# A change to a kernel

A Trainium2 kernel in Tile. Each change is traced through the code before it is run; then its result is given, and at the end why.

## The inputs

From the reference program:

~~~python
D_MODEL = 1024
BATCH = 1
SEQ = 1024
DEPTH = 2
GRID_W = 64
CTX_LEN = 256
HEAD_DIM = 64
SWA_HEADS = 6
SWA_KV_HEADS = 2
WINDOW = 128
GLB_HEADS = 6
GLB_KV_HEADS = 2
MLA_HEADS = 4
MLA_NOPE_DIM = 64
MLA_ROPE_DIM = 32
MLA_V_DIM = 64
MLA_Q_RANK = 256
MLA_KV_RANK = 128
MIX_WIDTH = (SWA_HEADS + GLB_HEADS) * HEAD_DIM + MLA_HEADS * MLA_V_DIM
BLOCK = 128
ROPE_THETA = 10000.0
N_EXPERTS = 16
N_GROUPS = 4
EXPERTS_PER_GROUP = N_EXPERTS // N_GROUPS
TOPK_GROUPS = 1
GROUP_SCORE_TOPK = 2
TOP_K = 2
D_EXPERT = 512
D_SHARED = 512
MOE_BLOCK = 128
EPS = 1e-6
NEG_INF = -1e30
IN_SPLIT_SIZES = (SWA_HEADS * HEAD_DIM, SWA_KV_HEADS * HEAD_DIM, SWA_KV_HEADS * HEAD_DIM,
                  GLB_HEADS * HEAD_DIM, GLB_KV_HEADS * HEAD_DIM, GLB_KV_HEADS * HEAD_DIM,
                  MLA_Q_RANK, MLA_KV_RANK, MLA_ROPE_DIM)
IN_WIDTH = sum(IN_SPLIT_SIZES)
IN_SPLIT_POINTS = tuple(int(p) for p in np.cumsum(IN_SPLIT_SIZES)[:-1])
_drawn_inputs = setup_inputs
def setup_inputs(seed: int = 0) -> dict:
    key = jax.random.key(seed)
    ks = jax.random.split(key, 26)
    L, D, E = DEPTH, D_MODEL, N_EXPERTS
    def nrm(k, shape, s):
        return jax.random.normal(k, shape, jnp.float32) * s
    return {
        "x": nrm(ks[0], (BATCH, SEQ, D), 1.0),
        "c": nrm(ks[1], (BATCH, D), 1.0),
        "ctx": nrm(ks[2], (BATCH, CTX_LEN, D), 1.0),
        "c_ctx": nrm(ks[3], (D,), 1.0),
        "w_mod": nrm(ks[4], (L, D, 6 * D), 0.5 * D ** -0.5),
        "b_mod": nrm(ks[5], (L, 6 * D), 0.02),
        "norm_mix_g": 1.0 + nrm(ks[6], (L, D), 0.1),
        "norm_ffn_g": 1.0 + nrm(ks[7], (L, D), 0.1),
        "w_in": nrm(ks[8], (L, D, IN_WIDTH), D ** -0.5),
        "w_out": nrm(ks[9], (L, MIX_WIDTH, D), MIX_WIDTH ** -0.5),
        "swa_sink": nrm(ks[10], (L, SWA_HEADS), 0.5),
        "glb_q_gain": 1.0 + nrm(ks[11], (L, HEAD_DIM), 0.1),
        "glb_k_gain": 1.0 + nrm(ks[12], (L, HEAD_DIM), 0.1),
        "mla_q_gain": 1.0 + nrm(ks[13], (L, MLA_Q_RANK), 0.1),
        "mla_w_uq": nrm(ks[14], (L, MLA_Q_RANK, MLA_HEADS * (MLA_NOPE_DIM + MLA_ROPE_DIM)), MLA_Q_RANK ** -0.5),
        "mla_kv_gain": 1.0 + nrm(ks[15], (L, MLA_KV_RANK), 0.1),
        "mla_w_ukv": nrm(ks[16], (L, MLA_KV_RANK, MLA_HEADS * (MLA_NOPE_DIM + MLA_V_DIM)), MLA_KV_RANK ** -0.5),
        "router_w": nrm(ks[17], (D, E), D ** -0.5),
        "router_bias": nrm(ks[18], (E,), 0.01),
        "exp_w_gate": nrm(ks[19], (L, E, D, D_EXPERT), D ** -0.5),
        "exp_w_up": nrm(ks[20], (L, E, D, D_EXPERT), D ** -0.5),
        "exp_w_down": nrm(ks[21], (L, E, D_EXPERT, D), D_EXPERT ** -0.5),
        "shr_w_gate": nrm(ks[22], (L, D, D_SHARED), D ** -0.5),
        "shr_w_up": nrm(ks[23], (L, D, D_SHARED), D ** -0.5),
        "shr_w_down": nrm(ks[24], (L, D_SHARED, D), D_SHARED ** -0.5),
        "final_norm_g": 1.0 + nrm(ks[25], (D,), 0.1),
    }
def setup_inputs(seed=0):
    import zlib
    import numpy as np
    out = dict(_drawn_inputs(seed))
    spreads = {}
    factors = {'swa_sink': 8.0, 'glb_q_gain': 5.028, 'glb_k_gain': 6.778, 'mla_q_gain': 4.125}
    for name, (base, spread) in spreads.items():
        noise = np.random.default_rng([zlib.crc32(name.encode()), seed]).standard_normal(out[name].shape)
        drawn = base * np.exp(spread * noise) if base else spread * noise
        out[name] = __import__('jax').numpy.asarray(drawn.astype(out[name].dtype))
    for name, factor in factors.items():
        out[name] = (out[name] * factor).astype(out[name].dtype)
    return out
~~~

## The kernel

This version passes the check below. Parts that the changes do not touch are left out, as marked.

~~~python
from contextlib import ExitStack
import numpy as np
import concourse.bass as bass
import concourse.tile as tile
from concourse import mybir
F32 = mybir.dt.float32
F32R = mybir.dt.float32r
BF16 = mybir.dt.bfloat16
I32 = mybir.dt.int32
AF = mybir.ActivationFunctionType
OP = mybir.AluOpType
AX = mybir.AxisListType
ET = mybir.EngineType
PSUM = bass.MemoryType.PSUM
DRAM = bass.MemoryType.DRAM
P = 128
D = 1024
KD = D // P
DEPTH = 2
NB = 10
NCB = 2
T = NB * P
CTX = NCB * P
E = 16
CAP = 256
OVF = 18
NSLOT = E * CAP + OVF * P
IN_W = 1696
GRP = ((0, 448), (448, 896), (896, 1280), (1280, 1696))
EPS = 1e-6
# ... lines 31 to 36 stand in the diff
for _n, _w in _CONST:
    COFF[_n] = (_o, _o + _w)
    _o += _w
CW = _o
def host_consts():
    c = {}
    i = np.arange(128)
    c["ident"] = np.eye(128)
    c["tri"] = (i[:, None] < i[None, :]) * 1.0
    sel = np.zeros((128, 2))
    for j in range(4):
        sel[32 * j, 0] = 1.0
        sel[32 * j + 1, 1] = 1.0
    c["sel"] = sel
    m = np.zeros((128, 3, 128))
    m[:, 0] = np.where(i[None, :] >= i[:, None], 0.0, NEG)
    m[:, 2] = np.where(i[None, :] <= i[:, None], 0.0, NEG)
    c["mask"] = np.concatenate([np.zeros((128, CTX)), m.reshape(128, 384)], axis=1)
    c["tok"] = i[:, None] + 128.0 * np.arange(NB)[None, :]
    c["iota"] = np.tile(np.arange(E), (128, 1))
    c["key16"] = np.tile(E - np.arange(E), (128, 1))
    c["key4"] = np.tile(4 - np.arange(4), (128, 1))
    c["lev"] = np.tile(128.0 * np.arange(8), (128, 1))
    c["blk"] = np.tile(np.arange(OVF), (128, 1))
    t = np.arange(1024).reshape(8, 128).T
    for d in (64, 32):
# ... lines 63 to 74 left out
class Net:
    def __init__(self, tc, I, out, dbg=None):
        self.tc, self.nc, self.I, self.out, self.dbg = tc, tc.nc, I, out, dbg or {}
        self.es = ExitStack()
    def pool(self, es, name, bufs=1, space=None):
        kw = {} if space is None else {"space": space}
        if space is None or space == PSUM:
            kw["reuse_waits"] = "tile"
        return es.enter_context(self.tc.tile_pool(name=name, bufs=bufs, **kw))
    def t(self, pool, tag, shape, dt=F32, bufs=None):
        kw = {} if bufs is None else {"bufs": bufs}
        return pool.tile(list(shape), dt, name=tag, tag=tag, **kw)
    def split(self, hi, lo, src):
        self.nc.scalar.copy(hi, src)
        self.nc.vector.tensor_tensor(lo, src, hi.bitcast(F32), op=OP.subtract)
    def mm3(self, ps, ah, al, bh, bl, start, stop):
        mm = self.nc.tensor.matmul
        mm(ps, ah, bh, start=start, stop=False)
        mm(ps, ah, bl, start=False, stop=False)
        mm(ps, al, bh, start=False, stop=stop)
    def rinv(self, pool, ss, n, w=1, tag="ri"):
        nc = self.nc
        ms = self.t(pool, tag + "m", [P, w])
        nc.vector.tensor_scalar(ms[:], ss, 1.0 / n, EPS, op0=OP.mult, op1=OP.add)
        r = self.t(pool, tag, [P, w])
        nc.gpsimd.tensor_tensor(r[:], ms[:], self.mhalf[:, 0:1].to_broadcast([P, w]), op=OP.pow)
        return r
    def const(self, pool, first, last):
        a, b = COFF[first][0], COFF[last][1]
        t = self.t(pool, "c_" + first, [P, b - a])
        self.nc.sync.dma_start(t[:], self.I["consts"][:, a:b])
# ... lines 106 to 109 left out
    def setup(self):
        nc, I = self.nc, self.I
        es = self.es
        self.cp = self.pool(es, "consts")
        self.dr = self.pool(es, "scratch", space=DRAM)
        cp = self.cp
        self.c = {}
        self.const(cp, "ident", "ident")
        tes = ExitStack()
        tp = self.pool(tes, "once")
        c2 = self.const(tp, "tri", "sel")
        self.ident = self.c["ident"]
# ... lines 122 to 133 left out
        craw = self.t(tp, "craw", [P, 2, KD])
        nc.scalar.dma_start(craw[:, 0], I["c"].rearrange("o (k p) -> p (o k)", p=P))
        nc.scalar.dma_start(craw[:, 1], I["c_ctx"].rearrange("(k p) -> p k", p=P))
# ... lines 137 to 139 left out
        rraw = self.t(tp, "rraw", [P, KD, E])
        nc.scalar.dma_start(rraw[:], I["router_w"].rearrange("(k p) e -> p k e", p=P))
        self.split(self.rw[:, :, 0:E], self.rw[:, :, E:2 * E], rraw[:])
        tes.close()
        self.rb = self.t(cp, "rb", [P, E])
        nc.scalar.dma_start(self.rb[:], I["router_bias"].partition_broadcast(P))
        self.mod = [[self.dr.tile([2, D], F32, name=f"mod{l}_{s}", tag=f"mod{l}_{s}") for s in range(6)]
                    for l in range(DEPTH)]
        d = lambda n, s, dt=F32: self.dr.tile(s, dt, name=n, tag=n)
        self.ys = d("ys", [NSLOT, D])
        self.h2 = d("h2", [T, D])
        self.S = []
        for l in range(DEPTH):
            self.S.append(dict(
                q=d(f"q{l}", [2, 6, P, T]), k=d(f"k{l}", [2, 2, P, T]),
                v=d(f"v{l}", [8, P, NB, P]), mq=d(f"mq{l}", [2, 4, 96, T]), mk=d(f"mk{l}", [2, 4, 96, T]),
                x=[d(f"x{l}_{b}", [P, D], F32) for b in range(NB)],
                h2=self.h2, xs=[d(f"xs{l}_{b}", [P, D], F32) for b in range(NB)],
                ys=self.ys, tok=d(f"tok{l}", [NSLOT, 1], F32)))
    def mods(self, pool, ps, l, c0, W, bufs=2, q=None):
        for f in self.mod_steps(pool, ps, l, c0, W, bufs, q):
            f()
    def mod_steps(self, pool, ps, l, c0, W, bufs, q):
        nc, I = self.nc, self.I
        q = q or nc.scalar
        st = {}
        def load():
            w = st["w"] = self.t(pool, "wmod", [P, KD, W], bufs=bufs)
            src = I["w_mod"][l, :, c0:c0 + W].rearrange("(k p) n -> p k n", p=P)
            nc.sync.dma_start(w[:, 0:4], src[:, 0:4])
            nc.sync.dma_start(w[:, 4:8], src[:, 4:8])
        def first():
            m = st["m"] = ps(self, "m1", [P, 512])
            for k in range(KD):
                j = 32 * (k % 4)
                nc.tensor.matmul(m[j:j + 32, 0:W], self.scT[:, k, :], st["w"][:, k, :], start=(k < 4), stop=(k >= 4))
        def parts():
            hl = st["hl"] = self.t(pool, "mhl", [P, 2, W], F32R, bufs=1)
            self.split(hl[:, 0], hl[:, 1], st["m"][:, 0:W])
        def fold():
            m2 = st["m2"] = ps(self, "m2", [P, 512])
            hl = st["hl"]
            nc.tensor.matmul(m2[0:2, 0:W], self.sel[:], hl[:, 0], start=True, stop=False)
            nc.tensor.matmul(m2[0:2, 0:W], self.sel[:], hl[:, 1], start=False, stop=True)
        def rows():
            row = self.t(pool, "mrow", [2, 3, W], bufs=1)
            q.dma_start(row[:, 0], I["b_mod"][l, c0:c0 + W].partition_broadcast(2))
            seg, at = divmod(c0, D)
            if seg in (1, 4):
                g = I["norm_mix_g" if seg == 1 else "norm_ffn_g"][l, at:at + W]
                q.dma_start(row[:, 2], g.partition_broadcast(2))
            nc.vector.tensor_tensor(row[:, 1], st["m2"][0:2, 0:W], row[:, 0], op=OP.add)
            if seg in (1, 4):
                nc.vector.scalar_tensor_tensor(row[:, 1], row[:, 1], 1.0, row[:, 2], op0=OP.add, op1=OP.mult)
            q.dma_start(self.mod[l][seg][:, at:at + W], row[:, 1])
        return [load, first, parts, fold, rows]
    def mrow(self, pool, tag, l, seg, s, bufs=1):
        t = self.t(pool, tag, [P, D], bufs=bufs)
        self.nc.scalar.dma_start(t[:], self.mod[l][seg][s, :].partition_broadcast(P))
        return t
    def norm_mod(self, pool, x, A, B, bufs=1):
        nc = self.nc
        junk = self.t(pool, "h", [P, D], bufs=bufs)
        ss = self.t(pool, "ss", [P, 1], bufs=2)
        nc.scalar.activation(junk[:], x, AF.Square, accum_out=ss[:])
        r = self.rinv(pool, ss[:], D)
        nc.vector.scalar_tensor_tensor(junk[:], x, r[:], A, op0=OP.mult, op1=OP.mult)
        nc.vector.tensor_tensor(junk[:], junk[:], B, op=OP.add)
        return junk
    def transp8(self, hT, h, ps):
        nc = self.nc
        for g in range(2):
            tp = ps(self, "tp", [P, 4, P])
            for j in range(4):
                k = 4 * g + j
                nc.tensor.transpose(tp[:, j], h[:, k * P:(k + 1) * P], self.ident)
            self.split(hT[:, 0, 4 * g:4 * g + 4], hT[:, 1, 4 * g:4 * g + 4], tp[:])
    def combine(self, pool, l, b, gate, tag="h", bufs=2):
        nc, S = self.nc, self.S[l]
        x = self.t(pool, "x", [P, D], bufs=bufs - 1)
        nc.sync.dma_start(x[:], S["xs"][b])
        y = []
        for j in range(2):
            y.append(self.t(pool, tag, [P, D], bufs=bufs))
            nc.gpsimd.indirect_dma_start(
                out=y[j][:], out_offset=None, in_=S["ys"][:, :],
# ... lines 226 to 228 left out
        nc.vector.scalar_tensor_tensor(a[:], a[:], self.wts[:, b, 1:2], y[0][:], op0=OP.mult, op1=OP.add)
        nc.vector.tensor_tensor(a[:], a[:], gate, op=OP.mult)
        nc.vector.tensor_tensor(x[:], x[:], a[:], op=OP.add)
# ... lines 232 to 242 left out
        nc.vector.tensor_tensor(out, src, cb, op=OP.mult)
        nc.vector.tensor_tensor(out, out, tmp, op=OP.add)
    def qkv(self, l):
        nc, I, tc = self.nc, self.I, self.tc
        S = self.S[l]
        es = ExitStack()
        with es:
            wp = self.pool(es, "qkvw")
# ... lines 251 to 260 left out
            rp = self.pool(es, "qkvr")
            hp = self.pool(es, "qkvh")
            wh, wl = {}, {}
            for g, (a, b) in enumerate(GRP):
                for kh in range(2):
                    w = b - a
                    raw = self.t(rp, "raw", [P, 4, 448], bufs=2)
# ... lines 268 to 273 left out
            raw = self.t(rp, "raw", [P, 4, 448], bufs=2)
# ... lines 275 to 277 left out
            raw = self.t(rp, "raw", [P, 4, 448], bufs=2)
            raw = raw[:].rearrange("p a b -> p (a b)")[:, 0:512]
# ... lines 280 to 299 left out
            def front(b):
# ... lines 301 to 307 left out
                if l == 0:
                    x = self.t(hp, "x", [P, D], bufs=1)
                    src = I["x"][0, (b - NCB) * P:(b - NCB + 1) * P] if lat else I["ctx"][0, b * P:(b + 1) * P]
# ... lines 311 to 316 left out
            def trans(h):
                hT = self.t(hp, "hT", [P, 2, KD, P], F32R, bufs=2)
                self.transp8(hT, h, ps)
                return hT
            hT = trans(front(0))
            for b in range(NB):
# ... lines 323 to 325 left out
                if b + 1 < NB:
                    hT = trans(h)
# ... lines 328 to 341 left out
    def block_qkv(self, hp, ps, l, b, pg, uq, ukv, gq, gm, gt, tables):
        nc, S = self.nc, self.S[l]
# ... lines 344 to 406 left out
        tp = ps(self, "aux", [P, 4, P])
# ... lines 408 to 431 left out
        def pairs(name, srcs):
            n = len(srcs)
            HT = self.t(hp, "sT", [P, 2, 4, P], F32R, bufs=2)
            tp = ps(self, "aux", [P, 4, P])
# ... lines 436 to 449 left out
        for name, M in (("mq", MQ), ("mk", MK)):
# ... lines 451 to 453 left out
            tp = ps(self, "aux", [P, 4, P])
# ... lines 455 to 459 left out
    def attention(self, l, yT, extra):
        nc, I = self.nc, self.I
        S = self.S[l]
        es = ExitStack()
        with es:
# ... lines 465 to 486 left out
            with self.tc.manual_schedule(engines={ET.PE, ET.Activation, ET.DVE, ET.Pool}):
                todo = []
                lag = []
                for n in range(len(units) + 3):
# ... lines 491 to 499 left out
                    for i in range(parts):
                        if i == min(LAG, parts - 1) and n >= 1:
                            left = todo[done:]
                            todo = left + lag
# ... lines 504 to 512 left out
                    todo = todo[done:]
# ... lines 514 to 548 left out
    def load_head(self, ap, l, h, old):
        nc, S = self.nc, self.S[l]
        L = dict(old) if old else {}
        if h < 12:
            g = h // 6
            kv = (h % 6) // 3
            if h % 3 == 0:
# ... lines 556 to 560 left out
                V = self.t(ap, "V", [P, NB, P], F32R, bufs=2)
# ... lines 562 to 569 left out
        else:
# ... lines 571 to 577 left out
            V = self.t(ap, "V", [P, NB, P], F32R, bufs=2)
# ... lines 579 to 581 left out
    def softmax(self, ap, pp, l, h, qb, L, Pd, sk):
# ... lines 583 to 596 left out
        def score(dst, a, b):
            mm = nc.tensor.matmul
            if mla:
                self.mm3(dst, Q[0:96, 0, qs], Q[0:96, 1, qs], K[0:96, 0, a:b], K[0:96, 1, a:b], True, True)
            else:
                mm(dst, Q[:, 0, qs], K[:, 0, a:b], start=True, stop=False)
                mm(dst, Q[0:64, 0, qs], K[0:64, 1, a:b], start=False, stop=True)
        w = CTX + nl
        def swa_score():
# ... lines 606 to 615 left out
            if qb == NCB:
# ... lines 617 to 620 left out
            for i, (a, b, m) in enumerate(mk):
                nc.vector.tensor_tensor_reduce(sm[:, a:b], pl[:, a:b], mask[:, m:m + b - a], -1.0, init,
                                               OP.add, OP.min, st[:, i:i + 1])
# ... lines 624 to 660 left out
        def norm():
            st, p = d["st"], d["p"]
            tot = st[:, 4:5]
            if nl and not swa:
                tot = st[:, 10:11]
                nc.gpsimd.tensor_tensor(tot, st[:, 4:5], st[:, 5:6], op=OP.add)
            nc.vector.reciprocal(st[:, 11:12], tot)
            nc.gpsimd.tensor_tensor(p[:, 0:w], p[:, 0:w], st[:, 11:12].to_broadcast([P, w]), op=OP.mult)
        return {"sl": sl, "sc": sc, "mx": mx, "exp": exp, "norm": norm}
    def pv(self, ap, pp, yT, h, r, L, Pd):
        nc = self.nc
        V = L["V"]
        q0, q1 = r
        nq = q1 - q0
        lat = q0 >= NCB
        swa = h < 6
        tiles = [(kb, q0, q1) for kb in range(NCB)]
        if lat:
            for kb in range(NCB, NB):
# ... lines 680 to 683 left out
                if a < b:
                    tiles.append((kb, a, b))
        st = {}
        def trans(i):
            kb, a, b = tiles[i]
            tp = st["tp", i] = self.t(pp, "tp", [P, 4, P], bufs=2)
            for qb in range(a, b):
                p, k0 = Pd[qb]
                c = kb * P if kb < NCB else CTX + kb * P - k0
                nc.tensor.transpose(tp[:, qb - a], p[:, c:c + P], self.ident)
        def split(i):
            kb, a, b = tiles[i]
            pt = st[i] = self.t(ap, "pt", [P, 2, 4, P], F32R, bufs=4)
            n = b - a
            self.split(pt[:, 0, 0:n], pt[:, 1, 0:n], st["tp", i][:, 0:n])
        def prod(i):
# ... lines 700 to 709 left out
            if i == len(tiles) - 1:
# ... lines 711 to 715 left out
                nc.gpsimd.tensor_tensor(yT[z:z + 64, h // 2, q0 * P:q1 * P], yt[:, 0, 0:w], yt[:, 1, 0:w], op=OP.add)
        def pv(i):
            self.prods.append(lambda: prod(i))
            if len(self.prods) > 2:
                self.prods.pop(0)()
        return [dict(t=lambda i=i: trans(i), split=lambda i=i: split(i), pv=lambda i=i: pv(i))
                for i in range(len(tiles))]
    def wout(self, l, yT):
        nc, I = self.nc, self.I
        S = self.S[l]
        last = l == DEPTH - 1
        es = ExitStack()
        with es:
            wp = self.pool(es, "wo")
            pp = self.pool(es, "wop", space=PSUM)
            rp = self.pool(es, "wor")
            PSB = {"tp": 2, "o": 2, "lg": 2}
            ps = lambda s, tag, shape: s.t(pp, tag, shape, bufs=PSB[tag])
            w = {}
            for k in range(4):
                raw = self.t(rp, "raw", [P, 2, D], bufs=3)
                nc.sync.dma_start(raw[:], I["w_out"][l, k * 256:(k + 1) * 256].rearrange("(k p) n -> p k n", p=P))
                w[k] = self.t(wp, f"wo{k}", [P, 2, 2, D], F32R)
                self.split(w[k][:, 0], w[k][:, 1], raw[:])
            for b in range(NCB if last else 0, NB):
                lat = b >= NCB
                s = 0 if lat else 1
                if b in (0, NCB):
                    gate = self.mrow(wp, "gate", l, 2, s)
                    A = self.mrow(wp, "A", l, 4, s)
                    B = self.mrow(wp, "B", l, 3, s)
                x = self.t(rp, "x", [P, D], bufs=2)
                if l == 0:
                    src = I["x"][0, (b - NCB) * P:(b - NCB + 1) * P] if lat else I["ctx"][0, b * P:(b + 1) * P]
                else:
                    src = S["x"][b]
                nc.scalar.dma_start(x[:], src)
                yh = self.t(rp, "yh", [P, 2, KD, P], F32R, bufs=2)
                self.split(yh[:, 0], yh[:, 1], yT[:, :, b * P:(b + 1) * P])
                g = self.t(rp, "g", [P, D], bufs=1)
                for n in range(2):
                    o = ps(self, "o", [P, 512])
                    c = slice(n * 512, (n + 1) * 512)
# ... lines 759 to 761 left out
                    nc.vector.tensor_tensor(g[:, c], o[:], gate[:, c], op=OP.mult)
                nc.gpsimd.tensor_tensor(x[:], x[:], g[:], op=OP.add)
                nc.sync.dma_start(S["x"][b], x[:])
                h = self.norm_mod(rp, x[:], A[:], B[:], bufs=2)
                nc.sync.dma_start(S["h2"][b * P:(b + 1) * P, :], h[:])
                hT = self.t(rp, "hT", [P, 2, KD, P], F32R, bufs=2)
                self.transp8(hT, h, ps)
                lg = ps(self, "lg", [P, 2 * E])
                for k in range(KD):
                    nc.tensor.matmul(lg[:], hT[:, 0, k], self.rw[:, k], start=(k == 0), stop=False)
                    nc.tensor.matmul(lg[:, 0:E], hT[:, 1, k], self.rw[:, k, 0:E], start=False, stop=(k == KD - 1))
                t16 = self.t(rp, "t16", [P, 2, E], bufs=2)
                nc.scalar.copy(t16[:, 0], lg[:, E:2 * E])
                nc.vector.tensor_tensor(t16[:, 1], lg[:, 0:E], t16[:, 0], op=OP.add)
                nc.scalar.activation(self.sc[:, b], t16[:, 1], AF.Sigmoid)
            if last:
                nc.vector.memset(self.sc[:, 0:NCB], 0.5)
    def route(self, l, rt, ps):
        nc = self.nc
        S = self.S[l]
        V, G = nc.vector, nc.gpsimd
        b0 = NCB if l == DEPTH - 1 else 0
        nb = NB - b0
        self.const(rt, "tok", "blk")
        c = self.c
        sc = self.sc[:, b0:NB]
        T3 = lambda tag, *s: self.t(rt, tag, [P, *s])
        tt, ts = V.tensor_tensor, V.tensor_scalar
        red = lambda o, i, op: V.tensor_reduce(o, i, axis=AX.X, op=op)
# ... lines 791 to 803 stand in the diff
            red(m[:], v, OP.max)
            tt(o, v, bc(m, n), op=OP.is_equal)
            tt(o, o, row(key, n), op=OP.mult)
            red(m[:], o, OP.max)
            tt(o, o, bc(m, n), op=OP.is_equal)
        g1 = T3("g1", nb, 4)
        first_max(g1[:], gs[:], c["key4"], 4)
        gb = g1[:].rearrange("p b (g o) -> p b g o", o=1).to_broadcast([P, nb, 4, 4])
        mb = T3("mb", nb, E)
        mb4 = mb[:].rearrange("p b (g i) -> p b g i", i=4)
        tt(mb4, bi[:].rearrange("p b (g i) -> p b g i", i=4), gb, op=OP.mult)
        pen = T3("pen", nb, 4)
        ts(pen[:], g1[:], 1.0, 1e30, op0=OP.subtract, op1=OP.mult)
        tt(mb4, mb4, pen[:].rearrange("p b (g o) -> p b g o", o=1).to_broadcast([P, nb, 4, 4]), op=OP.add)
        oh = [T3(f"oh{j}", nb, E) for j in range(2)]
        first_max(oh[0][:], mb[:], c["key16"], E)
        V.scalar_tensor_tensor(mb[:], oh[0][:], -3e30, mb[:], op0=OP.mult, op1=OP.add)
        first_max(oh[1][:], mb[:], c["key16"], E)
        tmp = T3("tmp", nb, E)
        w = [T3(f"w{j}", nb) for j in range(2)]
        for j in range(2):
            tt(tmp[:], sc, oh[j][:], op=OP.mult)
            red(w[j][:], tmp[:], OP.add)
        tt(m[:], w[0][:], w[1][:], op=OP.add)
        V.reciprocal(m[:], m[:])
        for j in range(2):
# ... lines 830 to 835 stand in the diff
        nc.tensor.matmul(p2[:], self.oneb[:], A[:], start=True, stop=True)
        rk = T3("rk", nb, E)
        V.tensor_copy(rk[:], p1[:])
        cum = T3("cum", nb + 1, E)
        V.memset(cum[:, 0], 0.0)
        for b in range(nb):
            tt(cum[:, b + 1], p2[:, b], cum[:, b], op=OP.add)
        tt(rk[:], rk[:], cum[:, 0:nb], op=OP.add)
        cnt = cum[:, nb]
        ov = T3("ov", E)
        ts(ov[:], cnt, float(CAP), None, op0=OP.subtract)
        lv = T3("lv", E, 8)
        tt(lv[:], ov[:, :, None].to_broadcast([P, E, 8]),
           c["lev"].rearrange("p (o j) -> p o j", o=1).to_broadcast([P, E, 8]), op=OP.is_gt)
        nbk = T3("nbk", 2, E)
        red(nbk[:, 0], lv[:], OP.add)
        cur = nbk[:, 0]
        nx = T3("pf", 4, E)
        for i, s in enumerate((1, 2, 4, 8)):
            V.tensor_copy(nx[:, i, 0:s], cur[:, 0:s])
            tt(nx[:, i, s:], cur[:, s:], cur[:, 0:E - s], op=OP.add)
            cur = nx[:, i]
# ... lines 858 to 868 stand in the diff
        fl = T3("fl", E)
        ts(fl[:], cnt, float(P), None, op0=OP.is_gt)
        self.flag = self.t(self.rtp, "flag", [P, E + 1], I32)
        V.tensor_copy(self.flag[:, 0:E], fl[:])
        V.tensor_copy(self.flag[:, E:E + 1], end[:, E - 1:E])
        q = [T3(f"q{j}", nb) for j in range(6)]
        sf = T3("sf", nb, 2)
        for j in range(2):
            for src, dst in ((rk[:], q[0]), (row(c["iota"], E), q[1]), (row(base[:], E), q[2])):
                tt(tmp[:], oh[j][:], src, op=OP.mult)
                red(dst[:], tmp[:], OP.add)
            ts(q[3][:], q[0][:], float(CAP), None, op0=OP.is_ge)
            ts(q[4][:], q[1][:], float(CAP), None, op0=OP.mult)
            tt(q[5][:], q[4][:], q[0][:], op=OP.add)
            ts(q[2][:], q[2][:], float(P), float(E * CAP - CAP), op0=OP.mult, op1=OP.add)
            tt(q[2][:], q[2][:], q[4][:], op=OP.subtract)
            tt(q[2][:], q[2][:], q[3][:], op=OP.mult)
# ... lines 886 to 892 stand in the diff
            for j in range(2):
# ... lines 894 to 908 stand in the diff
                nc.sync.dma_start(r[:, m], src[m][i * 256:(i + 1) * 256, :].rearrange("(k p) n -> p k n", p=P))
# ... lines 910 to 927 stand in the diff
    def act(self, hp, g):
        a = self.t(hp, "a", [P, 512], bufs=2)
        self.nc.scalar.activation(a[:], g[0][:], AF.Silu)
        self.nc.vector.tensor_tensor(a[:], g[1][:], a[:], op=OP.mult)
        return a
    def actT(self, hp, ps, a):
        tp = ps(self, "tp", [P, 4, P])
        for k in range(4):
            self.nc.tensor.transpose(tp[:, k], a[:, k * P:(k + 1) * P], self.ident)
        aT = self.t(hp, "aT", [P, 2, 4, P], F32R, bufs=2)
        self.split(aT[:, 0], aT[:, 1], tp[:])
        return aT
    def y_out(self, hp, o, dst):
# ... lines 941 to 947 stand in the diff
        last = l == DEPTH - 1
        b0 = NCB if last else 0
        es = ExitStack()
# ... lines 951 to 1048 stand in the diff
        ge = self.t(hp, "ovg", [P, 1], I32, bufs=1)
        nc.vector.tensor_copy(ge[:], self.gidx[:, ds(i + 2 * E, 1)])
# ... lines 1051 to 1064 stand in the diff
        es = ExitStack()
        with es:
            fp = self.pool(es, "fin")
            gate = self.mrow(fp, "gate", DEPTH - 1, 5, 0)
            fg = self.t(fp, "fg", [P, D])
            nc.scalar.dma_start(fg[:], I["final_norm_g"].partition_broadcast(P))
            for b in range(NCB, NB):
                x = self.combine(fp, DEPTH - 1, b, gate[:], "y", 4)
                o = self.t(fp, "o", [P, D], bufs=2)
                ss = self.t(fp, "ss", [P, 1], bufs=2)
                nc.scalar.activation(o[:], x[:], AF.Square, accum_out=ss[:])
                r = self.rinv(fp, ss[:], D)
                nc.vector.scalar_tensor_tensor(o[:], x[:], r[:], fg[:], op0=OP.mult, op1=OP.mult)
                nc.scalar.dma_start(self.out[0, (b - NCB) * P:(b - NCB + 1) * P, :], o[:])
    def run(self, upto=99):
        with self.es:
            self.setup()
            self.rtp = self.pool(self.es, "rtp")
            self.sc = self.t(self.rtp, "sc", [P, NB, E])
            self.wts = self.t(self.rtp, "wts", [P, NB, 2])
            self.slot = self.t(self.rtp, "slot", [P, NB, 2], I32)
            n = 0
            for l in range(DEPTH):
                self.qkv(l)
                n += 1
                if n >= upto:
                    return
                yes = ExitStack()
                with yes:
# ... lines 1094 to 1096 left out
                    def extra(es, pp, l=l):
                        if l:
                            return []
                        mp = self.pool(es, "modw")
                        psm = lambda s, tag, shape: s.t(pp, "tp", shape, bufs=2)
                        todo = [(0, i) for i in range(8, 24)] + [(1, i) for i in range(24)]
                        return [self.mod_steps(mp, psm, l, i * 256, 256, 1, nc.sync) for l, i in todo]
# ... lines 1104 to 1116 left out
_INS = ["x", "c", "ctx", "c_ctx", "w_mod", "b_mod", "norm_mix_g", "norm_ffn_g", "w_in", "w_out", "swa_sink",
        "glb_q_gain", "glb_k_gain", "mla_q_gain", "mla_w_uq", "mla_kv_gain", "mla_w_ukv", "router_w", "router_bias",
        "exp_w_gate", "exp_w_up", "exp_w_down", "shr_w_gate", "shr_w_up", "shr_w_down", "final_norm_g"]
def kernel(**inputs):
# ... lines 1121 to 1123 left out
    arrays, I = {}, {}
    for name in _INS + ["consts"]:
        a = host_consts() if name == "consts" else np.ascontiguousarray(inputs[name])
        arrays[f"in_{name}_dram"] = a
        I[name] = nc.dram_tensor(f"in_{name}_dram", a.shape, mybir.dt.from_np(a.dtype), kind="ExternalInput").ap()
    out = nc.dram_tensor("out_0_dram", (1, 1024, D), F32, kind="ExternalOutput").ap()
    with tile.TileContext(nc) as tc:
        Net(tc, I, out).run()
    r = run_bass_kernel_spmd(nc, [arrays], core_ids=[0])
    return r.results[0]["out_0_dram"]
~~~

## The check

Each version is built for the chip and then run in the instruction-level simulator with its race detector on. The run must end, and the outputs must be finite and agree with the reference within bounds. A version can fail by a data race, a semaphore race, a deadlock, NaN or inf, wrong values, a read of memory that it has not written, or a refusal by the build. The simulator fills memory that was never written with NaN and refuses most reads of bytes that still belong to an earlier tile. Tile gives a tile its slot at its first write; tiles of one tag take their slots in the order in which the code first writes them, while other ready work may be reordered; a deadlock over slots is found when the kernel is built. The race detector takes semaphore waits and drains, with what follows from them, as order. Queue order serves between TensorE's matmuls and transposes, except in the row-tile case below; on another engine it does not order a compute instruction's write after an earlier compute instruction's read, whatever the distance. It also counts as data races, when nothing orders them, two engines on one PSUM bank and 32-partition quadrant, reads included; two matmuls from different row tiles of one tiling mode into one bank and quadrant; and two Pool instructions in which different Q7 cores both read or both write the same 16 partitions, the cores being counted from each operand's start partition. A wait on an engine's compute instruction covers its earlier compute instructions. Most reads of SBUF or PSUM bytes last written under another tensor's name are refused, padding included.

## Change 1, to the kernel above

~~~diff
--- before.py
+++ after.py
@@ -31,6 +31,8 @@
 NEG = -1e30
 MLA_SCALE = 96.0 ** -0.5
 PBUF = 10
+RING = 8
+RAWS = 2
 _CONST = (("ident", 128), ("c64", 512), ("s64", 512), ("c32", 256), ("s32", 256), ("mask", 640),
           ("tok", NB), ("iota", E), ("key16", E), ("key4", 4), ("lev", 8), ("blk", OVF), ("tri", 128), ("sel", 2))
 COFF, _o = {}, 0
@@ -791,13 +793,13 @@
         row = lambda ap, n: ap.rearrange("p (o e) -> p o e", o=1).to_broadcast([P, nb, n])
         bi = T3("bi", nb, E)
         tt(bi[:], sc, row(self.rb[:], E), op=OP.add)
-        pr = T3("pr", nb * 4, 6)
+        pr = T3("pr", OVF * E)[:, 0:nb * 24].rearrange("p (b j) -> p b j", j=6)
         b4 = bi[:].rearrange("p b (g i) -> p (b g) i", i=4)
         tt(pr[:, :, 0:3], b4[:, :, 0:3], b4[:, :, 1:4], op=OP.add)
         tt(pr[:, :, 3:5], b4[:, :, 0:2], b4[:, :, 2:4], op=OP.add)
         tt(pr[:, :, 5:6], b4[:, :, 0:1], b4[:, :, 3:4], op=OP.add)
         gs = T3("gs", nb, 4)
-        red(gs[:].rearrange("p b g -> p (b g)"), pr[:], OP.max)
+        red(gs[:].rearrange("p b g -> p (b g)"), pr, OP.max)
         m = T3("m", nb)
         bc = lambda a, n: a[:, :, None].to_broadcast([P, nb, n])
         def first_max(o, v, key, n):
@@ -830,6 +832,7 @@
             tt(self.wts[:, b0:NB, j], w[j][:], m[:], op=OP.mult)
         A = self.t(rt, "A", [P, nb, E], BF16)
         tt(A[:], oh[0][:], oh[1][:], op=OP.add)
+        yield
         p1 = ps(self, "tp", [P, nb, E])
         nc.tensor.matmul(p1[:], self.trib[:], A[:], start=True, stop=True)
         p2 = ps(self, "tp", [P, nb, E])
@@ -858,11 +861,11 @@
         end = cur
         base = T3("base", E)
         tt(base[:], end, nbk[:, 0], op=OP.subtract)
-        ob = T3("ob", OVF, E)
-        tt(ob[:], end.rearrange("p (o e) -> p o e", o=1).to_broadcast([P, OVF, E]),
+        ob = T3("pr", OVF * E)[:].rearrange("p (b e) -> p b e", e=E)
+        tt(ob, end.rearrange("p (o e) -> p o e", o=1).to_broadcast([P, OVF, E]),
            c["blk"][:, :, None].to_broadcast([P, OVF, E]), op=OP.is_le)
         oe = T3("oe", OVF)
-        red(oe[:], ob[:], OP.add)
+        red(oe[:], ob, OP.add)
         ts(oe[:], oe[:], float(E - 1), None, op0=OP.min)
         self.oei = self.t(self.rtp, "oei", [P, OVF], I32)
         V.tensor_copy(self.oei[:], oe[:])
@@ -886,7 +889,7 @@
             tt(sf[:, :, j], q[5][:], q[2][:], op=OP.add)
         V.tensor_copy(self.slot[:, b0:NB], sf[:])
         nt = NSLOT // P
-        z = self.t(rt, "z", [nt, P])
+        z = self.t(rt, "zr", [nt, P])
         V.memset(z[:], float(b0 * P))
         nc.sync.dma_start(S["tok"][:, :].rearrange("(c p) o -> c (p o)", p=P), z[:])
         for b in range(b0, NB):
@@ -894,15 +897,17 @@
                 G.indirect_dma_start(
                     out=S["tok"][:, :], out_offset=bass.IndirectOffsetOnAxis(ap=self.slot[:, b, j:j + 1], axis=0),
                     in_=c["tok"][:, b:b + 1], in_offset=None)
+        yield
         zr = self.t(rt, "zr", [nt, P])
         nc.sync.dma_start(zr[:], S["tok"][:, :].rearrange("(c p) o -> c (p o)", p=P))
         pt = ps(self, "tp", [P, 4, P])
         nc.tensor.transpose(pt[:, 0, 0:nt], zr[:], self.ident[0:nt, 0:nt])
         self.gidx = self.t(self.rtp, "gidx", [P, nt], I32)
         V.tensor_copy(self.gidx[:], pt[:, 0, 0:nt])
-    def load_piece(self, wp, rp, kind, i, src, raw_bufs=2, ring=7):
+        yield
+    def load_raw(self, rp, kind, i, src):
         nc = self.nc
-        raw = self.t(rp, "raw", [P, 2048], bufs=raw_bufs)
+        raw = self.t(rp, "raw", [P, 2048], bufs=RAWS)
         if kind == "gu":
             r = raw[:].rearrange("p (m k n) -> p m k n", m=2, k=2)
             for m in range(2):
@@ -910,18 +915,21 @@
         else:
             r = raw[:].rearrange("p (k n) -> p k n", k=4)
             nc.sync.dma_start(r, src[2][:, i * 512:(i + 1) * 512].rearrange("(k p) n -> p k n", p=P))
-        w = self.t(wp, "w", [P, 2, 2048], F32R, bufs=ring)
+        return raw
+    def load_piece(self, wp, rp, kind, i, src):
+        raw = self.load_raw(rp, kind, i, src)
+        w = self.t(wp, "w", [P, 2, 2048], F32R, bufs=RING)
         self.split(w[:, 0], w[:, 1], raw[:])
         return w
-    def gu_mm(self, g, hT, w):
-        for kp in range(4):
+    def gu_mm(self, g, hT, w, kps=range(4)):
+        for kp in kps:
             for m in range(2):
                 for k2 in range(2):
                     k = 2 * kp + k2
                     c = slice((2 * m + k2) * 512, (2 * m + k2 + 1) * 512)
                     self.mm3(g[m][:], hT[:, 0, k], hT[:, 1, k], w[kp][:, 0, c], w[kp][:, 1, c], k == 0, k == KD - 1)
-    def d_mm(self, o, aT, w):
-        for n in range(2):
+    def d_mm(self, o, aT, w, ns=range(2)):
+        for n in ns:
             for k in range(4):
                 c = slice(k * 512, (k + 1) * 512)
                 self.mm3(o[n][:], aT[:, 0, k], aT[:, 1, k], w[n][:, 0, c], w[n][:, 1, c], k == 0, k == 3)
@@ -941,7 +949,7 @@
         y = self.t(hp, "y", [P, D], bufs=2)
         self.nc.scalar.copy(y[:, 0:512], o[0][:])
         self.nc.vector.tensor_copy(y[:, 512:1024], o[1][:])
-        self.nc.sync.dma_start(dst, y[:])
+        self.nc.gpsimd.dma_start(dst, y[:])
     def moe(self, l):
         nc, I, tc = self.nc, self.I, self.tc
         S = self.S[l]
@@ -951,98 +959,188 @@
         with es:
             pp = self.pool(es, "moep", space=PSUM)
             hp = self.pool(es, "moeh")
-            rt = self.pool(es, "route")
             wp = self.pool(es, "moew")
             rp = self.pool(es, "moer")
             PSB = {"tp": 2, "g": 2, "u": 2, "o": 2}
             ps = lambda s, tag, shape: s.t(pp, tag, shape, bufs=PSB[tag])
             two = lambda: (ps(self, "g", [P, 512]), ps(self, "u", [P, 512]))
             outp = lambda: (ps(self, "o", [P, 512]), ps(self, "o", [P, 512]))
-            def hidden(src=None, idx=None):
+            def fetch(src=None, idx=None):
                 hr = self.t(hp, "hr", [P, D], bufs=2)
                 if idx is None:
-                    nc.scalar.dma_start(hr[:], src)
+                    nc.sync.dma_start(hr[:], src)
                 else:
                     nc.gpsimd.indirect_dma_start(out=hr[:], out_offset=None, in_=S["h2"][:, :],
                                                  in_offset=bass.IndirectOffsetOnAxis(ap=idx, axis=0))
+                return hr
+            def hidden(hr):
                 hT = self.t(hp, "hT", [P, 2, KD, P], F32R, bufs=2)
-                self.transp8(hT, hr, ps)
+                def half(g):
+                    tp = ps(self, "tp", [P, 4, P])
+                    for j in range(4):
+                        k = 4 * g + j
+                        nc.tensor.transpose(tp[:, j], hr[:, k * P:(k + 1) * P], self.ident)
+                    self.split(hT[:, 0, 4 * g:4 * g + 4], hT[:, 1, 4 * g:4 * g + 4], tp[:])
+                return hT, half
+            def both(hr):
+                hT, half = hidden(hr)
+                half(0)
+                half(1)
                 return hT
-            src = (I["shr_w_gate"][l], I["shr_w_up"][l], I["shr_w_down"][l])
-            wg = [self.load_piece(wp, rp, "gu", i, src) for i in range(4)]
-            wd = [self.load_piece(wp, rp, "d", i, src) for i in range(2)]
-            for b in range(b0, NB):
-                hT = hidden(S["h2"][b * P:(b + 1) * P, :])
-                g = two()
-                self.gu_mm(g, hT, wg)
-                aT = self.actT(hp, ps, self.act(hp, g))
-                o = outp()
-                self.d_mm(o, aT, wd)
+            shr = (I["shr_w_gate"][l], I["shr_w_up"][l], I["shr_w_down"][l])
+            srcs = [(I["exp_w_gate"][l, e], I["exp_w_up"][l, e], I["exp_w_down"][l, e]) for e in range(E)]
+            order = [("gu", -1, i) for i in range(4)] + [("d", -1, i) for i in range(2)]
+            order += [("gu", 0, i) for i in range(4)]
+            for e in range(1, E + 1):
+                if e < E:
+                    order += [("gu", e, i) for i in range(4)]
+                order += [("d", e - 1, i) for i in range(2)]
+            W = {}
+            todo = list(order)
+            def piece(n=1):
+                for _ in range(n):
+                    if todo:
+                        kind, e, i = todo.pop(0)
+                        W[kind, e, i] = self.load_piece(wp, rp, kind, i, shr if e < 0 else srcs[e])
+            gus = lambda e: [W["gu", e, i] for i in range(4)]
+            ds_ = lambda e: [W["d", e, i] for i in range(2)]
+            rt_es = ExitStack()
+            rt = self.pool(rt_es, "route")
+            gate = {}
+            def gates(b):
                 if b in (b0, NCB):
-                    gate = self.mrow(hp, "gate", l, 5, 0 if b >= NCB else 1)
-                x = self.t(hp, "y", [P, D], bufs=2)
-                nc.scalar.dma_start(x[:], S["x"][b])
-                for n in range(2):
-                    z = self.t(hp, "a", [P, 512], bufs=2)
-                    c = slice(n * 512, n * 512 + 512)
-                    nc.vector.tensor_tensor(z[:], o[n][:], gate[:, c], op=OP.mult)
-                    nc.gpsimd.tensor_tensor(x[:, c], x[:, c], z[:], op=OP.add)
-                nc.sync.dma_start(S["xs"][b], x[:])
-                if b == b0:
-                    self.route(l, rt, ps)
-            srcs = [(I["exp_w_gate"][l, e], I["exp_w_up"][l, e], I["exp_w_down"][l, e]) for e in range(E)]
-            ctx = {}
-            def gather(e):
-                ctx[e] = {"hT": [hidden(idx=self.gidx[:, 2 * e + i:2 * e + i + 1]) for i in range(2)]}
-            def skip(o, lhs, rhs):
-                for t in o:
-                    nc.tensor.matmul(t[:], lhs, rhs, start=True, stop=True)
-            def down(e, i):
-                c = ctx[e]
-                aT = self.actT(hp, ps, c["a"][i])
-                return aT
-            vals = {}
-            gather(0)
-            for e in range(E + 1):
-                if e < E:
-                    vals[e] = nc.values_load(self.flag[0:1, e:e + 1], engines=[ET.PE], min_val=0, max_val=1,
-                                             skip_runtime_bounds_check_because="a comparison's result")
-                    c = ctx[e]
-                    c["wg"] = [self.load_piece(wp, rp, "gu", i, srcs[e]) for i in range(4)]
-                    g = two()
-                    self.gu_mm(g, c["hT"][0], c["wg"])
-                    c["a"] = [self.act(hp, g)]
-                if e:
-                    d = ctx[e - 1]
-                    d["wd"] = [self.load_piece(wp, rp, "d", i, srcs[e - 1]) for i in range(2)]
-                    aT = self.actT(hp, ps, d["a"][0])
-                    o = outp()
-                    self.d_mm(o, aT, d["wd"])
-                    self.y_out(hp, o, S["ys"][2 * (e - 1) * P:(2 * e - 1) * P, :])
-                if e < E:
-                    g = two()
-                    for arm in tc.Switch({ET.PE: vals[e]}, 2):
-                        if arm:
-                            self.gu_mm(g, c["hT"][1], c["wg"])
-                        else:
-                            skip(g, c["hT"][1][:, 0, 0], c["wg"][0][:, 0, 0:512])
-                    c["a"].append(self.act(hp, g))
-                    if e + 1 < E:
-                        gather(e + 1)
-                if e:
-                    aT = self.actT(hp, ps, d["a"][1])
-                    o = outp()
-                    for arm in tc.Switch({ET.PE: vals[e - 1]}, 2):
-                        if arm:
-                            self.d_mm(o, aT, d["wd"])
-                        else:
-                            skip(o, aT[:, 0, 0], d["wd"][0][:, 0, 0:512])
-                    self.y_out(hp, o, S["ys"][(2 * e - 1) * P:2 * e * P, :])
+                    g = self.t(rt, "gate", [P, D])
+                    nc.sync.dma_start(g[:], self.mod[l][5][0 if b >= NCB else 1, :].partition_broadcast(P))
+                    gate[0] = g
+            def sh_out(b, o, n):
+                c = slice(n * 512, n * 512 + 512)
+                if n == 0:
+                    gate["x"] = self.t(hp, "y", [P, D], bufs=2)
+                    nc.sync.dma_start(gate["x"][:], S["x"][b])
+                    gates(b)
+                x = gate["x"]
+                z = self.t(rt, "z5", [P, 512], bufs=1)
+                nc.vector.tensor_tensor(z[:], o[n][:], gate[0][:, c], op=OP.mult)
+                nc.gpsimd.tensor_tensor(x[:, c], x[:, c], z[:], op=OP.add)
+                if n == 1:
+                    nc.gpsimd.dma_start(S["xs"][b], x[:])
+            with tc.manual_schedule(engines={ET.PE, ET.Activation, ET.DVE, ET.Pool}):
+                routing = self.route(l, rt, ps)
+                blocks = list(range(b0, NB))
+                hr = {b0: fetch(S["h2"][b0 * P:(b0 + 1) * P, :])}
+                hT = {b0: both(hr[b0])}
+                next(routing)
+                piece(4)
+                a = {}
+                for b in blocks + [NB]:
+                    if b < NB:
+                        if b + 1 < NB:
+                            hr[b + 1] = fetch(S["h2"][(b + 1) * P:(b + 2) * P, :])
+                        g = two()
+                        self.gu_mm(g, hT[b], gus(-1), range(0, 2))
+                    if b == b0:
+                        piece(2)
+                    if b > b0:
+                        aT = self.actT(hp, ps, a[b - 1])
+                    if b < NB:
+                        self.gu_mm(g, hT[b], gus(-1), range(2, 4))
+                        if b > b0 and b < b0 + 4:
+                            piece()
+                        a[b] = self.act(hp, g)
+                    if b + 1 < NB:
+                        hT[b + 1], half = hidden(hr[b + 1])
+                        half(0)
+                    if b > b0:
+                        o = outp()
+                        self.d_mm(o, aT, ds_(-1), [0])
+                        sh_out(b - 1, o, 0)
+                    if b + 1 < NB:
+                        half(1)
+                    if b > b0:
+                        self.d_mm(o, aT, ds_(-1), [1])
+                        sh_out(b - 1, o, 1)
+                    if b in (b0 + 1, b0 + 5):
+                        next(routing)
+                    if b == NB - 1:
+                        hr = [fetch(idx=self.gidx[:, i:i + 1]) for i in range(2)]
+                rt_es.close()
+                self.routed(l, hp, ps, two, outp, fetch, hidden, both, hr, piece, W, gus, ds_)
             nov = nc.values_load(self.flag[0:1, E:E + 1], min_val=0, max_val=OVF,
                                  skip_runtime_bounds_check_because="bounded by the number of assignments")
             with tc.For_i(0, nov, 1) as i:
-                self.overflow(l, hp, ps, wp, rp, i, hidden, two, outp)
-    def overflow(self, l, hp, ps, wp, rp, i, hidden, two, outp):
+                self.overflow(l, hp, ps, wp, rp, i, fetch, both, two, outp)
+    def routed(self, l, hp, ps, two, outp, fetch, hidden, both, hr, piece, W, gus, ds_):
+        nc, tc = self.nc, self.tc
+        S = self.S[l]
+        def skip(o, lhs, rhs):
+            for t in o:
+                nc.tensor.matmul(t[:], lhs, rhs, start=True, stop=True)
+        hT = {(0, i): both(hr[i]) for i in range(2)}
+        piece(1)
+        a, vals = {}, {}
+        for e in range(E + 1):
+            more = e + 1 < E
+            if e < E:
+                vals[e] = nc.values_load(self.flag[0:1, e:e + 1], engines=[ET.PE], min_val=0, max_val=1,
+                                         skip_runtime_bounds_check_because="a comparison's result")
+            if more:
+                hr = [fetch(idx=self.gidx[:, 2 * e + 2 + i:2 * e + 3 + i]) for i in range(2)]
+            if e < E:
+                w = gus(e)
+                g = two()
+                self.gu_mm(g, hT[e, 0], w, [0])
+                if more:
+                    piece(2)
+                self.gu_mm(g, hT[e, 0], w, [1])
+            aT = []
+            if e:
+                aT.append(self.actT(hp, ps, a[e - 1, 0]))
+            if e < E:
+                self.gu_mm(g, hT[e, 0], w, [2])
+            if e:
+                aT.append(self.actT(hp, ps, a[e - 1, 1]))
+            if e < E:
+                self.gu_mm(g, hT[e, 0], w, [3])
+                if more:
+                    piece(1)
+                a[e, 0] = self.act(hp, g)
+                g = two()
+                for arm in tc.Switch({ET.PE: vals[e]}, 2):
+                    if arm:
+                        self.gu_mm(g, hT[e, 1], w)
+                    else:
+                        skip(g, hT[e, 1][:, 0, 0], w[0][:, 0, 0:512])
+                a[e, 1] = self.act(hp, g)
+                piece(1)
+            if more:
+                hT[e + 1, 0], half = hidden(hr[0])
+                half(0)
+            if e:
+                d = ds_(e - 1)
+                o = outp()
+                self.d_mm(o, aT[0], d, [0])
+            if more:
+                half(1)
+            if e:
+                self.d_mm(o, aT[0], d, [1])
+                piece(1)
+                self.y_out(hp, o, S["ys"][2 * (e - 1) * P:(2 * e - 1) * P, :])
+            if more:
+                hT[e + 1, 1], half = hidden(hr[1])
+                half(0)
+            if e:
+                o = outp()
+                for arm in tc.Switch({ET.PE: vals[e - 1]}, 2):
+                    if arm:
+                        self.d_mm(o, aT[1], d)
+                    else:
+                        skip(o, aT[1][:, 0, 0], d[0][:, 0, 0:512])
+            piece(1)
+            if more:
+                half(1)
+            if e:
+                self.y_out(hp, o, S["ys"][(2 * e - 1) * P:2 * e * P, :])
+    def overflow(self, l, hp, ps, wp, rp, i, fetch, both, two, outp):
         nc, I = self.nc, self.I
         S = self.S[l]
         ds = bass.ds
@@ -1051,14 +1149,16 @@
         e = nc.values_load(self.oei[0:1, ds(i, 1)], engines=[ET.SP], min_val=0, max_val=E - 1,
                            skip_runtime_bounds_check_because="clamped")
         src = tuple(I[n][l, ds(e, 1)].rearrange("o k n -> (o k) n") for n in ("exp_w_gate", "exp_w_up", "exp_w_down"))
-        hT = hidden(idx=ge[:])
-        wg = [self.load_piece(wp, rp, "gu", j, src) for j in range(4)]
+        hT = both(fetch(idx=ge[:]))
         g = two()
-        self.gu_mm(g, hT, wg)
-        wd = [self.load_piece(wp, rp, "d", j, src) for j in range(2)]
+        for j in range(4):
+            w = self.load_piece(wp, rp, "gu", j, src)
+            self.gu_mm(g, hT, {j: w}, [j])
         aT = self.actT(hp, ps, self.act(hp, g))
         o = outp()
-        self.d_mm(o, aT, wd)
+        for j in range(2):
+            w = self.load_piece(wp, rp, "d", j, src)
+            self.d_mm(o, aT, {j: w}, [j])
         self.y_out(hp, o, S["ys"][ds(i * P + E * CAP, P), :])
     def final(self):
         nc, I = self.nc, self.I
~~~

### Trace

1. Hunks in order.
- Constants `RING = 8` (was `ring=7`) and `RAWS = 2`.
- `pr` becomes a [P, 288] tile of tag "pr", viewed to `nb * 24` columns.
- `route` gains three `yield`s.
- `ob` takes tag "pr"; `z` takes tag "zr". Both tags have one slot.
- `load_raw` is split out; `gu_mm` and `d_mm` take index lists; the `y_out` store moves to GpSimd.
- `moe`: pool "route" opens last and closes early, and holds "gate" and "z5". Issue order is fixed by `manual_schedule` on PE, Activation, DVE and Pool. Pieces come from `order`.
- `overflow` interleaves loads and matmuls.

2. Shared tags. `pr` needs 240 columns for nb=10, within 288 = 18*16. Its last read is `red(gs...)`, earlier on DVE than the write of `ob`. `z` is read by its DMA to `tok`; `zr` is written after the scatters, which follow that DMA. Both slots are free before their second tile. `m`, `p1` and `p2` keep their order; `p1` and `p2` take both "tp" slots and are released within the same `next(routing)`.

3. Generator steps. Calls come before the loop, at b0+1 and at b0+5: three calls, three yields. For l=1, b0+5=7 < NB-1=9, so `self.gidx` is written before `fetch(idx=self.gidx[...])`.

4. Space per partition. "w": 8*16 = 128 KiB. "raw": 16. hp: "hr" 8, "hT" 16, "a" 4, "aT" 8, "y" 8 = 44. Growth is 16 KiB from the ring, plus 2 for "z5", less 1.1 for "ob" and 0.5 for "z"; "gate" only changes pool. The printed tags give 188 plus "route" of roughly 14 and "rtp" near 1, about 203 KiB before "consts". The Trainium skill, "SBUF — State Buffer", puts the usable size near 208 KiB. The tiles of "consts" are in lines left out, so the total cannot be formed; a refusal for space is possible but not shown.

5. Ring in the shared phase. `piece(4)`, `piece(2)`, then three calls at b0+1..b0+3: nine pieces, indices 0 to 8. Piece 8 is ("gu",0,2). With eight slots it needs one of the first eight released. Pieces 0 to 3 are read by `gu_mm(g, hT[b], gus(-1), ...)` up to b=NB-1, pieces 4 and 5 up to b=NB, pieces 6 and 7 only in `routed`. Is the count right? The condition `b > b0 and b < b0 + 4` holds for b0+1, b0+2, b0+3: three. Total 4+2+3 = 9. `routed` then has `piece(1)`, giving ten = 6+4, exactly what `gus(0)` needs, so the count stands.

6. Following piece 8. `load_piece` calls `self.split(w[:, 0], w[:, 1], raw[:])`, whose first write is `nc.scalar.copy(hi, src)` on Activation. It is written at b=b0+3, just before `a[b] = self.act(hp, g)`, whose Silu is on Activation and whose multiply is on DVE. The slot comes at this first write. The earliest release is piece 0, after `gu_mm(..., range(0, 2))` of b=NB-1=9. That matmul writes `g` tiles of tags "g" and "u", two slots each. For l=0: g of b=3 and b=4 hold the slots, and g of b=5 needs g of b=3 released by `act` at b=3. It also needs `hT[9]`, whose splits sit later on Activation.

7. Does the order bind? The block is `manual_schedule(engines={ET.PE, ET.Activation, ET.DVE, ET.Pool})`, so these engines issue as the code writes. The Trainium skill, "PSUM — Partial Sum Buffer", states that the ScalarE and VectorE queues are strict FIFO. The cycle is: copy into piece 8 waits for release of piece 0; that release waits for the matmuls of b=9; they wait for `act` at b=3 and later splits; those stand behind the copy on Activation. Outside a manual schedule the copy could be held back while other ready work ran; here it cannot. Nothing printed breaks the cycle. For l=0 it is met at b=3.

8. Is any earlier fault met? "hr", two slots: `hr[b0]` is read by `both`, `hr[b+1]` by the halves in trip b; the sync fetch waits only on PE work already written. "hT": `hT[b+1]` is first written after `gu_mm` on `hT[b]`, and `hT[b-1]` is finished. "a": `a[b-1]` is consumed by `actT` before `a[b]` is written. "o": two tiles per trip, read by `sh_out`. "gate": the second tile at b=NCB follows the last DVE read for block 1. "raw": each is freed by its split, until piece 8. None of them blocks before b=3.

9. Routed phase, counted in case the shared phase passed. At e=0 live pieces are 6 to 9. `piece(2)` adds 10, 11; `piece(1)` 12; after the switch 13; the last `piece(1)` 14 = ("d",0,0). Piece 14 reuses the slot of piece 6, freed by the switch. At e=1: `piece(2)` gives 15 = ("d",0,1) and 16; then 17; then 18, after gu of expert 1 is done; 19 after `d_mm`; then 20 = ("d",1,0). `ds_(0)` finds 14 and 15, and at e=2 `gus(2)` finds 16 to 19. At e=15 `more` is false: todo starts at ("d",14,1), loaded by the unconditional `piece(1)` before `ds_(14)`; the next two calls give ("d",15,0) and ("d",15,1). The keys hold.

10. "a" in `routed`: both `actT` calls for e-1 precede `a[e, 0]`. "hT": `hT[e+1, 0]` is written after both products of expert e. "hr" at b=NB-1: two gathers follow the transposes of `hr[9]` in trip 8. These close as well.

11. Engines. `nc.gpsimd.dma_start(dst, y[:])` reads SBUF, fp32 to fp32, legal. `sh_out` reads one PSUM input on DVE; the GpSimd add touches SBUF only. `overflow` passes `{j: w}` with `[j]`, so `start` falls at k=0 and `stop` at k=7 as before.

12. Weighing. The ninth live tile of tag "w" against eight slots, under fixed issue order, is certain on every schedule and should be found when the kernel is built. A space refusal ranks second, since the sum is near the limit but incomplete. The forecast is a deadlock over the "w" ring at piece ("gu",0,2).

Verdict before the run: it deadlocks (chance of passing: 5 in 100).

### Result

The version deadlocked.

~~~text
DeadlockException: Deadlock detected!
Tile raw_12307 (needed by I-12308, InstDMACopy from kernel.py::914) is waiting for a slot of tag 'raw' (without tag= or offset=, a tile's tag is its name) of pool 'moer' (bufs=2); all of that tag's slots are held by raw_11466, raw_12276.
Tile w_11469 (needed by I-11470, InstTensorCopy from kernel.py::90) is waiting for a slot of tag 'w' (without tag= or offset=, a tile's tag is its name) of pool 'moew' (bufs=8); all of that tag's slots are held by w_10920, w_10926, w_10932, w_10938, w_10971, w_10976, w_11084, w_11350.
Tile y_11725 (needed by I-11726, InstDMACopy from kernel.py::1019) is waiting for a slot of tag 'y' (without tag= or offset=, a tile's tag is its name) of pool 'moeh' (bufs=2); all of that tag's slots are held by y_11497, y_11612.
Tile hr_11759 (needed by I-11760, InstDMACopy from kernel.py::971) is waiting for a slot of tag 'hr' (without tag= or offset=, a tile's tag is its name) of pool 'moeh' (bufs=2); all of that tag's slots are held by hr_11527, hr_11640.
If the tiles on a line above must be live at the same time, raise bufs= for their tag or give some of them another tag.
  line 1230, in kernel: with tile.TileContext(nc) as tc:
~~~

## Trying a fix

Steps 5 to 7 found it: w_11469 is piece 8, its copy at kernel.py::90 facing eight holders, pieces 0 to 7 (w_10920 to w_11350). The repair stops the shared phase at eight pieces and loads 8 and 9 afterwards, without a larger ring.

~~~diff
--- before.py
+++ after.py
@@ -1045,5 +1045,5 @@
                     if b < NB:
                         self.gu_mm(g, hT[b], gus(-1), range(2, 4))
-                        if b > b0 and b < b0 + 4:
+                        if b > b0 and b < b0 + 3:
                             piece()
                         a[b] = self.act(hp, g)
@@ -1077,5 +1077,5 @@
                 nc.tensor.matmul(t[:], lhs, rhs, start=True, stop=True)
         hT = {(0, i): both(hr[i]) for i in range(2)}
-        piece(1)
+        piece(2)
         a, vals = {}, {}
         for e in range(E + 1):
~~~

The shared phase now writes 4+2+2 = 8 pieces; pieces 8 and 9 come after its last matmul, when pieces 0 to 5 are released. `gus(0)` still finds 6 to 9, and later expert phases peak at eight live pieces, the first product's end at e>=1. The waits on "raw", "y" and "hr" follow from the blocked copy. No tile grows. Remaining risk is a fault hidden by the deadlock, such as a race in the reordered routing. Chance of passing: 80 in 100.

The patched version passed the check.

The patch cures the fault: the run confirms that eight slots suffice and that space holds with `RING = 8`; the patched version was not run on a chip. The shared loop gives up the early split of ("gu", 0, 2) into its "w" tile; the other loads ahead stay. The forecast's "at e>=1" is too wide: eight pieces are live at the first product's end for e=1 to 14, while at e=15 `more` is false.

## Why change 1 failed

A tile waits until a slot of its tag is free, as the message shows, and under `manual_schedule` Activation keeps the written order. So a copy whose slot is freed only through later Activation work can never issue. Before the change six shared pieces went into `ring=7`, the expert pieces were written after the shared loop, and no manual schedule stood over either.

On a chip. The build stops while the instructions are being ordered, so no program exists and nothing reaches a chip.

The trace in hindsight. Step 5 decided it with its count of nine tiles against eight slots, and steps 6 and 7 named the blocked instruction correctly.

Step 6 is false in "g of b=3 and b=4 hold the slots". The first matmul into g of b=4 needs `hT[4]`, whose `split` stands behind the blocked copy, so that tile is not yet written; the message lists no wait on "g".

Step 7 took the meaning of `manual_schedule` from its name; the result bears it out. Step 4 rested on left-out "consts" tiles and a rough "route" sum, and its growth count left out that tag "pr" grows from 240 to 288 columns, about 0.2 KiB. The patched version passed with `RING = 8` and every tile size unchanged, so space was not a fault. In step 11, `stop` at k=7 holds for `gu_mm` only; in `d_mm` it falls at k=3.

To carry over. When tiles are written ahead inside a `manual_schedule` block, count the tiles of the tag that are live at each first write against `bufs`. Where they exceed it, check that the last use of some holder does not wait on that first write.
